# Two-layer encoder with feed-forward, windowed attention and depthwise convolution branches

A Trainium2 kernel in raw Bass, and a series of changes to it. Each change is traced through the code, then its result is given.

The kernel runs two layers, each a feed-forward block, a mix of attention and convolution, and a second feed-forward block, on activations kept on chip. SP streams weights through a ring of four `stage` slots, ACT and Pool or DVE split each slot into `w_hi` and `w_lo`, and PE accumulates the products of the split operands in PSUM banks. In the feed-forward blocks DVE scales and evicts the banks, keeps the residual in `x` and prepares `xs_hi` and `xs_lo` with the squares for the next normalisation. In the mix PE, ACT and DVE each walk the 32 attention units, with convolution work interleaved. Everything across engines, and same-engine reuse of data off PE, is ordered by counting semaphores such as `split`, `used`, `evicted`, `x_split` and `sq_added`.

## The inputs

The reference program's inputs, by name, type and shape:

~~~text
x: float32 [1, 512, 1024]
ffn1_norm: float32 [2, 1024]
ffn1_w_gate: float32 [2, 1024, 2816]
ffn1_w_up: float32 [2, 1024, 2816]
ffn1_w_down: float32 [2, 2816, 1024]
mix_norm: float32 [2, 1024]
w_in: float32 [2, 1024, 1792]
conv_w: float32 [2, 31, 512]
conv_b: float32 [2, 512]
conv_ln_g: float32 [2, 512]
conv_ln_b: float32 [2, 512]
attn_sink: float32 [2, 8]
out_norm_conv: float32 [2, 512]
out_norm_attn: float32 [2, 512]
w_out: float32 [2, 1024, 1024]
ffn2_norm: float32 [2, 1024]
ffn2_w_gate: float32 [2, 1024, 2816]
ffn2_w_up: float32 [2, 1024, 2816]
ffn2_w_down: float32 [2, 2816, 1024]
final_norm: float32 [1024]
~~~

## The kernel

This version passes the check below. Parts that the changes do not touch are left out, as marked.

~~~python
import math
from contextlib import ExitStack
import numpy as np
import concourse.bass as bass
from concourse import mybir
P = 128
D_MODEL, SEQ, DEPTH, D_FF = 1024, 512, 2, 2816
D_CONV, CONV_WIDTH, HEAD_DIM = 512, 31, 64
N_Q_HEADS, N_KV_HEADS = 8, 2
GROUP = N_Q_HEADS // N_KV_HEADS
CONV_PAD = CONV_WIDTH // 2
EPS = 1e-6
MASKED = 1e30
ND = D_MODEL // P
NF = D_FF // P
NC = D_CONV // P
NB = SEQ // P
RING = 4
LINE = 64
BANKS = 4
DOWN = (6, 6, 5, 5)
assert sum(DOWN) == NF
IN_TILES = ["g0", "a0", "g1", "a1", "g2", "a2", "g3", "a3", "k", "q0", "q1", "q2", "q3", "v"]
IN_SLOTS = [(t,) for t in range(12)] + [(12, 0), (12, 1), (13, 0), (13, 1)]
IN_BANKS = [0, 1, 4, 5]
SQUARE_BANKS = [4, 5, 6, 7]
ZERO_AHEAD, ZERO_BETWEEN = 16, 2
LOW_AT = 4
ZERO_SQUARE, ZERO_ROOT = 3, 1
BY_POOL = 2
FFN_SLOTS, MIX_SLOTS = 2 * NF + 4 * ND, 24
LAYER_SLOTS = 2 * FFN_SLOTS + MIX_SLOTS
FFN_TURNS, MIX_TURNS = 2 * NF, 24
LAYER_TURNS = 2 * FFN_TURNS + MIX_TURNS
OUT_A_TURN, OUT_C_TURN = 16, 24
SCALED = [t for t, name in enumerate(IN_TILES) if name[0] in "gkq"]
assert LAYER_SLOTS % RING == 0 and LAYER_TURNS % BANKS == 0
STATS = ["ffn1", "mix", "mean", "var", "attn", "conv", "ffn2"]
ROOTS = ["ffn1", "mix", "var", "attn", "conv", "ffn2"]
BY_TOKEN = ["var", "attn", "conv"]
G_MIX, G_FFN2, G_NEXT = 0, 8, 16
CONV_W = 24
CONV_B = CONV_W + NC * CONV_WIDTH
LN_G, LN_B, G_CONV, G_ATTN = CONV_B + 4, CONV_B + 8, CONV_B + 12, CONV_B + 16
SINK = CONV_B + 20
N_PAR = SINK + N_Q_HEADS
ALU = mybir.AluOpType
ACT = mybir.ActivationFunctionType
# ... lines 49 to 51 left out
def keys_of(b):
    first = max(0, b - 1)
    return first, min(NB, b + 2) - first
def slope(kv, c):
    return 2.0 ** (-8.0 * (kv * GROUP + c + 1) / N_Q_HEADS)
PROBS = 3
PT_SLOTS = 4
N_GROUPS = 2 * NB
N_UNITS = N_GROUPS * GROUP
UNITS = [(g, c) for g in range(N_GROUPS) for c in range(GROUP)]
LEAD = 3 * GROUP
SINK_AT = [0, 7, 15, 22]
DEN_IN = [0, 2, 4, 5]
RECIP_AT = [4, 13, 19, 24]
SPREAD_AT = [13, 21, 25, 31]
KEEP_AT = [14, 22, 26, 31]
EVICT_AT = [16, 22, 28, 32]
WEIGH_AT = {10: (0, 0), 11: (0, 1), 18: (1, 0), 19: (1, 1), 20: (1, 2), 26: (2, 0), 27: (2, 1), 28: (2, 2)}
# ... lines 70 to 78 left out
ATT = attention_turns()
ATT_BANK = [(6, 4, 5, 0)[k] if k < 4 else (6, 4, 5, 0)[k - 4] if k < 8 else (1, 6, 4, 5, 0)[(k - 8) % 5]
            for k in range(len(ATT))]
ATT_BANK[ATT["spread", NB - 1, 0]] = 6
TURNS = list(ATT)
ATT_BEFORE = [next((TURNS[j] for j in range(k - 1, -1, -1) if ATT_BANK[j] == ATT_BANK[k]), None)
              for k in range(len(ATT))]
V_TAPS = 21
P_TAPS = CONV_WIDTH - V_TAPS
V_ADDS = V_TAPS - 1
V_ORDER = ([(0, t) for t in range(1, 9)]
# ... lines 90 to 95 left out
V_NO = {tap: n for n, tap in enumerate(V_ORDER)}
MERGE_BEFORE = {(1, 13): 0, (2, 6): 1}
FIRST_TAP_AT = {1: 0, 3: 1, 7: 2, 9: 3}
V_SPREAD = [0, 3, 5, 6, 6, 7, 5, 6, 5, 6, 5, 6, 4, 2]
P_SPREAD = [0, 1, 3, 3, 3, 3, 3, 3, 3, 3, 3, 2, 2, 2]
LATE_PRODUCTS = range(0, 18, 3)
LATE_TAPS = [0] + [0, 1] * 5 + [1] * 7
assert len(V_NO) == NC * V_ADDS and sum(V_SPREAD) + 2 + sum(LATE_TAPS) == NC * V_ADDS
assert sum(P_SPREAD) + len(LATE_PRODUCTS) == NC * P_TAPS
def encoder(nc, xT, first_gain, params, w_gu, w_down, w_in, w_out, out):
    with ExitStack() as ctx:
        def sb(name, shape, dt=F32, stack=ctx, align=32):
            return stack.enter_context(nc.sbuf_tensor(name, shape, dt, align_bytes=align))
        def sem(name):
            return ctx.enter_context(nc.semaphore(name))
# ... lines 111 to 166 left out
        LN_BANK = [6, 3, 6, 2]
# ... lines 168 to 174 left out
        bank = [ctx.enter_context(nc.psum_tensor(f"bank{i}", [P, SEQ], F32)) for i in range(8)]
# ... lines 176 to 254 left out
        def slot_no(l, n):
            return l * LAYER_SLOTS + n
        def turn_no(l, n):
            return l * LAYER_TURNS + n
        def stat_no(l, name):
            return l * len(STATS) + STATS.index(name)
        def root_no(l, name):
            return l * len(ROOTS) + ROOTS.index(name)
        def sum_no(l, name):
            return l * 3 + ("ffn1", "mix", "ffn2").index(name)
        def spread_no(l, name):
            return l * len(BY_TOKEN) + BY_TOKEN.index(name)
        def scaled_no(l, t):
            return l * len(SCALED) + SCALED.index(t)
        def prep_no(l, which):
            return l * 3 + which
        def chunk(t, m):
            return t[:, m, :] if isinstance(m, int) else t[:, bass.ds(m, 1), :].rearrange("p o n -> p (o n)")
        def column(t, m):
            return t[:, m:m + 1] if isinstance(m, int) else t[:, bass.ds(m, 1)]
        FFNS = [(0, 0, 0, 0, "ffn1"), (FFN_SLOTS + MIX_SLOTS, FFN_TURNS + MIX_TURNS, NF, 2, "ffn2")]
        MIX_S, MIX_T = FFN_SLOTS, FFN_TURNS
        stat_bank = {"ffn1": side_bank, "mix": side_bank, "ffn2": side_bank, "attn": side_bank, "mean": bank[3], "var": bank[2], "conv": bank[3]}
        def square_bank(m):
            return bank[SQUARE_BANKS[(m - 1) % len(SQUARE_BANKS)]]
        def in_bank(t):
            return bank[IN_BANKS[t % BANKS]]
        def att_bank(turn, g, c):
            return bank[ATT_BANK[ATT[turn, g, c]]]
        V_SLOT = BANKS - 1
# ... lines 285 to 287 left out
            def load(l, n, r, src, width):
                sp.wait_ge(split, slot_no(l, n) + 1)
                sp.dma_start(stage[:, r, 0:width], src).then_inc(landed[r], 16)
# ... lines 291 to 324 left out
        def _(pool):
# ... lines 326 to 337 left out
            def low(l, n, r):
                pool.wait_ge(hi_made, slot_no(l, n) + 1)
                nc.gpsimd.tensor_tensor(w_lo[:, r, :], stage[:, r, :], w_hi[:, r, :].bitcast(F32),
                                        ALU.subtract).then_inc(split, 1)
# ... lines 342 to 348 left out
            def ffn_steps(l, base, next_prep, last):
                with pool.Fori(0, NF // 2) as i:
                    for j in range(4):
                        low(l, base + i * 4 + j + RING, j)
                at = base + 2 * NF
                for j in range(4):
                    low(l, at + RING + j, j)
                add_square(next_prep, 0, first=True)
                with pool.Fori(1, ND - 1) as m:
                    for j in range(4):
                        low(l, at + m * 4 + RING + j, j)
                    add_square(next_prep, m)
                if not last:
                    for j in range(4):
                        low(l, at + ND * 4 + j, j)
# ... lines 364 to 369 left out
            for l in range(DEPTH):
# ... lines 371 to 373 left out
                def mix_low(s):
                    low(l, MIX_S + s + RING, s % RING)
# ... lines 376 to 398 left out
                def add_channel(c):
# ... lines 400 to 402 left out
                    nc.gpsimd.tensor_tensor(channel_sum[:], y_conv[:, 0, :] if c == 1 else channel_sum[:],
                                            y_conv[:, c, :], ALU.add).then_inc(channels_added, 1)
                done = 0
                for t in range(12):
# ... lines 407 to 430 left out
                for s in range(4):
                    low(l, MIX_S + 16 + s + RING, s % RING)
                    for m in (2 * s, 2 * s + 1):
                        pool.wait_ge(evicted, turn_no(l, MIX_T + OUT_A_TURN + m) + 1 + BANKS)
                        nc.gpsimd.tensor_tensor(x[:, m, :], x[:, m, :], work[:, m % BANKS, :],
                                                ALU.add).then_inc(x_half, 1)
                for s in range(4):
                    for m in (2 * s, 2 * s + 1):
# ... lines 439 to 446 left out
        def _(act):
            def high(l, n, r, uses):
                act.wait_ge(landed[r], uses * 16 + 16)
                act.wait_ge(used, slot_no(l, n) + 1)
                nc.scalar.activation(w_hi[:, r, :], stage[:, r, :], ACT.Copy).then_inc(hi_made, 1)
            def uses_of(l, n, r):
                return l * (LAYER_SLOTS // RING) + n
            def root(l, name, by_token=False):
                act.wait_ge(stat_made, stat_no(l, name) + 1)
                act.wait_ge(rstd_made, root_no(l, name) + 1)
                to, source = (std_token[:], stat_bank[name][:, 0:NB]) if by_token else (std[:], stat_bank[name][:])
                count = D_CONV if name in ("attn", "var", "conv") else D_MODEL
                nc.scalar.activation(to, source, ACT.Sqrt, bias=eps[:], scale=1.0 / count).then_inc(std_made, 1)
            def high_sum(l, name):
                act.wait_ge(sq_added, (sum_no(l, name) + 1) * ND)
                nc.scalar.activation(sum_hi[:], sq_sum[:], ACT.Copy).then_inc(sum_high, 1)
            def square_last(prep):
                act.wait_ge(x_kept, (prep // 3 * 2 + prep % 3) * ND)
                nc.scalar.activation(side_bank[:], x[:, ND - 1, :], ACT.Square).then_inc(squared, 1)
            def ffn_steps(l, base, turns, name, last):
                if name == "ffn2" or l == 0:
                    high_sum(l, name)
                root(l, name)
                with act.Fori(0, NF // 2) as i:
                    for j in range(2):
                        f = i * 2 + j
                        high(l, base + f * 2 + RING, 2 * j, uses_of(l, base // RING + 1 + i, 0))
                        act.wait_ge(evicted, turn_no(l, turns + f * 2) + 1 + BANKS)
                        nc.scalar.activation(work[:, 2 * j, :], work[:, 2 * j, :], ACT.Silu).then_inc(silu_made, 1)
                        high(l, base + f * 2 + 1 + RING, 2 * j + 1, uses_of(l, base // RING + 1 + i, 0))
                at = base + 2 * NF
                def down(m, first, end):
                    for j in range(first, end):
                        high(l, at + m * 4 + RING + j, j, uses_of(l, at // RING + 1 + m, 0))
                with act.Fori(0, ND - 1) as m:
                    down(m, 0, RING)
                if not last:
                    down(ND - 1, 0, RING - 1)
                    square_last(prep_no(l, 1))
                    high_sum(l, "mix")
                    down(ND - 1, RING - 1, RING)
# ... lines 488 to 499 left out
            def square_x(m):
                to = square_bank(m) if m else sq_sum
                if m > len(SQUARE_BANKS):
                    act.wait_ge(sq_added, m - len(SQUARE_BANKS) + 1)
                nc.scalar.activation(to[:], x[:, m, :], ACT.Square).then_inc(squared, 1)
            square_x(0)
            act.wait_ge(hi_made, 1)
# ... lines 507 to 514 left out
            for l in range(DEPTH):
# ... lines 516 to 522 left out
                def mix_high(s):
                    high(l, MIX_S + s + RING, s % RING, uses_of(l, (MIX_S + s) // RING + 1, 0))
                def tile_ready(t):
                    act.wait_ge(evicted, turn_no(l, MIX_T + t) + 1 + BANKS)
                def scaled_ready(t):
                    act.wait_ge(scaled, scaled_no(l, t) + 1)
                def gate_tanh(t):
                    scaled_ready(t)
                    nc.scalar.activation(in_bank(t)[:], in_bank(t)[:], ACT.Tanh, scale=0.5).then_inc(tanh_made, 1)
                def high_qk(t, hi):
                    scaled_ready(t)
                    nc.scalar.activation(hi, in_bank(t)[:], ACT.Copy).then_inc(qk_hi, 1)
# ... lines 535 to 551 left out
                def keep_factors(b):
                    act.wait_ge(factors_spread, l * NB + b + 1)
                    if b:
                        act.wait_ge(o_evicted, l * NB + b)
                    nc.scalar.activation(token_factors[:], att_bank("spread", b, 0)[:], ACT.Copy).then_inc(factors_kept, 1)
                def products(first, count):
                    for n in range(first, first + count):
# ... lines 559 to 562 left out
                        if t and add >= 3:
                            act.wait_ge(tap_added, l * NC * (P_TAPS - 1) + add - 2)
                        to = y_conv[:, c, :] if t == 0 else product[add % 3][:]
                        nc.scalar.activation(to, glu[:, c, V_TAPS + t:V_TAPS + t + SEQ], ACT.Copy,
                                             scale=par[:, at:at + 1]).then_inc(tap_product, 1)
                def keep_turned(g, c):
                    n = keys_of(g // 2)[1]
                    act.wait_ge(turned, l * N_UNITS + g * GROUP + c + 1)
                    if g >= PT_SLOTS and c == 0:
                        act.wait_ge(o_made, l * NB + (g - PT_SLOTS) // 2 + 1)
                    src = att_bank("turned", g, c)[:, 0:n * P].rearrange("p (k q) -> p k q", q=P)
                    nc.scalar.activation(pt[:, g % PT_SLOTS, 0:n, c, :], src, ACT.Copy).then_inc(pt_made, 1)
                def first_tap(c):
                    tile_ready(2 * c + 1)
# ... lines 577 to 609 left out
                act.wait_ge(v_turned, l + 1)
                nc.scalar.activation(v[:], side_bank[:].rearrange("p (b d) -> p b d", d=P), ACT.Copy).then_inc(v_made, 1)
                for c in range(3):
                    exp_scores(2, c)
                def square_channels(c):
                    act.wait_ge(centred, l * NC + c + 1)
                    nc.scalar.activation(channel_squares[c], y_conv[:, c, :], ACT.Square).then_inc(y_squared, 1)
                def high_attention(c, half):
                    at = slice(half * SEQ // 2, (half + 1) * SEQ // 2)
                    nc.scalar.activation(xs_hi[:, c, at], y_attn[:, c, at], ACT.Copy,
                                         scale=par[:, G_ATTN + c:G_ATTN + c + 1]).then_inc(y_hi_made, 1)
                for u, (g, c) in enumerate(UNITS):
                    keep_turned(g, c)
                    if u in KEEP_AT:
                        keep_factors(KEEP_AT.index(u))
                    late = u + LEAD - 1
                    if late < N_UNITS:
                        exp_scores(*UNITS[late])
                    if u in LATE_PRODUCTS:
                        products(done, 1)
                        done += 1
                    if u in SINK_AT:
                        exp_sink(SINK_AT.index(u))
                    if 29 <= u < 32:
                        square_channels(u - 29)
# ... lines 635 to 645 left out
                for c in range(NC):
                    nc.scalar.activation(squares[:, c, :], y_attn[:, c, :], ACT.Square).then_inc(y_squared, 1)
                root(l, "var", by_token=True)
                def activate_channels(c):
# ... lines 650 to 659 left out
                def square_results(c):
                    own = bank[LN_BANK[c]][:]
                    act.wait_ge(y_split, l * 3 * NC + 2 * NC + c + 1)
                    nc.scalar.activation(own if c else channel_squares[0], own, ACT.Square).then_inc(y_squared, 1)
                root(l, "attn", by_token=True)
                mix_high(16)
# ... lines 666 to 674 left out
                for m in range(ND):
# ... lines 676 to 678 left out
                    nc.scalar.activation(xs_hi[:, m, :], new_x, ACT.Copy,
                                         scale=par[:, G_FFN2 + m:G_FFN2 + m + 1]).then_inc(x_hi_made, 1)
                    act.wait_ge(sq_added, prep_no(l, 2) * ND + max(m - 1, 0))
                    act.wait_ge(x_copied, l * ND + m + 1)
                    nc.scalar.activation(x_square[m % 2][:], x[:, m, :], ACT.Square).then_inc(squared, 1)
# ... lines 684 to 700 left out
        def _(dve):
# ... lines 702 to 717 left out
            nc.vector.tensor_tensor(dist[:], dist[:], dist_neg[:], ALU.max).then_inc(consts_v, 1)
            def split_x(prep, m, gain, gain_at):
                dve.wait_ge(x_hi_made, prep * ND + m + 1)
                nc.vector.scalar_tensor_tensor(chunk(xs_lo, m), chunk(x, m), column(gain, gain_at + m),
                                               chunk(xs_hi, m).bitcast(F32), ALU.mult,
                                               ALU.subtract).then_inc(x_split, 1)
            def low_sum(l, name):
                dve.wait_ge(sum_high, sum_no(l, name) + 1)
                nc.vector.tensor_tensor(sum_lo[:], sq_sum[:], sum_hi[:].bitcast(F32), ALU.subtract).then_inc(sum_split, 1)
            def recip(l, name):
                dve.wait_ge(std_made, root_no(l, name) + 1)
                nc.vector.reciprocal(rstd[:], std[:]).then_inc(rstd_made, 1)
            def rstd_ready(l, name):
                dve.wait_ge(rstd_made, root_no(l, name) + 2)
            def token_recip(l, name):
                dve.wait_ge(std_made, root_no(l, name) + 1)
                nc.vector.reciprocal(rstd_token[:, int(name != "var"), :], std_token[:]).then_inc(rstd_made, 1)
# ... lines 735 to 738 left out
            def tile_summed(l, slot):
                dve.wait_ge(used, slot_no(l, slot) + 1 + RING)
            def scale_tile(b, w, inc=1):
                nc.vector.tensor_tensor(work[:, w, :], bank[b][:], rstd[:], ALU.mult).then_inc(evicted, inc)
            def own(l, turn):
                dve.wait_ge(evicted, turn_no(l, turn) + 1 + BANKS)
            def ffn_steps(l, base, turns, h_base, prep, name, gain_at, last=False):
                low_sum(l, name)
                recip(l, name)
                with dve.Fori(0, NF // 2) as i:
                    rstd_ready(l, name)
                    for j in range(2):
                        f = i * 2 + j
                        h_no = l * 2 * NF + h_base + f
                        for part in (2 * j, 2 * j + 1):
                            tile_summed(l, base + i * 4 + part)
                            scale_tile(part, part)
                        own(l, turns + f * 2 + 1)
                        dve.wait_ge(silu_made, h_no + 1)
                        nc.vector.tensor_tensor(work[:, 2 * j + 1, :], work[:, 2 * j, :], work[:, 2 * j + 1, :],
                                                ALU.mult).then_inc(h_made, 1)
                        dve.wait_ge(h_made, h_no + 1)
                        nc.vector.tensor_scalar(chunk(h_hi, f), work[:, 2 * j + 1, :], 1.0, None,
                                                ALU.mult).then_inc(h_hi_made, 1)
                        dve.wait_ge(h_hi_made, h_no + 1)
                        nc.vector.tensor_tensor(chunk(h_lo, f), work[:, 2 * j + 1, :], chunk(h_hi, f).bitcast(F32),
                                                ALU.subtract).then_inc(h_split, 1)
                dve.wait_ge(par_landed, l * 16 + 16)
                for m in range(ND):
                    new_x, no = bank[m % BANKS][:], (2 * l + h_base // NF) * ND + m + 1
                    tile_summed(l, base + 2 * NF + m * 4 + 3)
                    nc.vector.scalar_tensor_tensor(new_x, new_x, 0.5, x[:, m, :], ALU.mult,
                                                   ALU.add).then_inc(x_summed, 1)
                    dve.wait_ge(x_summed, no)
                    if last and m == ND - 1:
                        dve.wait_ge(squared, prep * ND + ND)
                    nc.vector.tensor_copy(x[:, m, :], new_x).then_inc(x_kept, 1)
                    if last:
                        if m < ND - 1:
                            dve.wait_ge(x_kept, no)
                            dve.wait_ge(sq_added, prep * ND + m)
                            nc.vector.tensor_tensor(sq[:], new_x, x[:, m, :], ALU.mult).then_inc(squared, 1)
                        continue
                    nc.vector.tensor_scalar(xs_hi[:, m, :], new_x, par[:, gain_at + m:gain_at + m + 1], None,
                                            ALU.mult).then_inc(x_hi_made, 1)
                    if m < ND - 1:
                        dve.wait_ge(x_kept, no)
                        dve.wait_ge(sq_added, prep * ND + m)
                        nc.vector.tensor_tensor(sq[:], new_x, x[:, m, :], ALU.mult).then_inc(squared, 1)
                    else:
                        dve.wait_ge(sq_added, prep * ND + m)
                        dve.wait_ge(squared, prep * ND + m + 1)
                        nc.vector.tensor_tensor(sq_sum[:], sq_sum[:], side_bank[:], ALU.add).then_inc(sq_added, 1)
                    dve.wait_ge(x_hi_made, prep * ND + m + 1)
                    nc.vector.scalar_tensor_tensor(xs_lo[:, m, :], new_x, par[:, gain_at + m:gain_at + m + 1],
                                                   xs_hi[:, m, :].bitcast(F32), ALU.mult,
                                                   ALU.subtract).then_inc(x_split, 1)
            def high_x(m, gain, gain_at):
                nc.vector.tensor_scalar(chunk(xs_hi, m), chunk(x, m), column(gain, gain_at + m), None,
                                        ALU.mult).then_inc(x_hi_made, 1)
            dve.wait_ge(landed[0], 16)
            nc.vector.tensor_scalar(w_hi[:, 0, :], stage[:, 0, :], 1.0, None, ALU.mult).then_inc(hi_made, 1)
            for m in range(ND):
                if m == LOW_AT:
                    dve.wait_ge(hi_made, 1)
                    nc.vector.tensor_tensor(w_lo[:, 0, :], stage[:, 0, :], w_hi[:, 0, :].bitcast(F32),
                                            ALU.subtract).then_inc(first_low, 1)
                split_x(0, m, gain0, 0)
            for m in range(1, ND):
                dve.wait_ge(squared, m + 1)
                if m > 1:
                    dve.wait_ge(sq_added, m)
                nc.vector.tensor_tensor(sq_sum[:], sq_sum[:], square_bank(m)[:],
                                        ALU.add).then_inc(sq_added, 2 if m == 1 else 1)
            for l in range(DEPTH):
                ffn_steps(l, 0, 0, 0, prep_no(l, 1), "ffn1", G_MIX)
                def turn(t):
                    return MIX_T + t
                def in_summed(t):
                    tile_summed(l, MIX_S + (t if t < 12 else 13 + 2 * (t - 12)))
# ... lines 819 to 823 left out
                def own_tile(t):
                    own(l, turn(t))
# ... lines 826 to 945 left out
                def add_channel_squares(c):
# ... lines 947 to 949 left out
                    nc.vector.tensor_tensor(channel_squares[0], channel_squares[0], channel_squares[c],
                                            ALU.add).then_inc(squares_added, 1)
                def split_attention(c, half):
                    at = slice(half * SEQ // 2, (half + 1) * SEQ // 2)
                    dve.wait_ge(y_hi_made, l * 3 * NC + half * NC + c + 1)
                    nc.vector.scalar_tensor_tensor(xs_lo[:, c, at], y_attn[:, c, at],
                                                   par[:, G_ATTN + c:G_ATTN + c + 1],
                                                   xs_hi[:, c, at].bitcast(F32), ALU.mult,
                                                   ALU.subtract).then_inc(y_split, 1)
                def centre(c):
                    nc.vector.scalar_tensor_tensor(y_conv[:, c, :], stat_bank["mean"][:], -1.0 / D_CONV,
                                                   y_conv[:, c, :], ALU.mult, ALU.add).then_inc(centred, 1)
                for u, (g, c) in enumerate(UNITS):
                    if u + LEAD < N_UNITS:
# ... lines 964 to 969 left out
                        taps(done, LATE_TAPS[u])
                        done += LATE_TAPS[u]
                    if u in RECIP_AT:
                        reciprocals(RECIP_AT.index(u))
                    if u in EVICT_AT:
                        normalise(EVICT_AT.index(u))
                    if u == len(LATE_TAPS):
                        merge(3)
                        dve.wait_ge(taps_merged, l * NC + NC)
                        dve.wait_ge(channels_added, l * (NC - 1) + NC - 2)
                        nc.vector.tensor_tensor(channel_sum[:], channel_sum[:], y_conv[:, NC - 1, :],
                                                ALU.add).then_inc(channels_added, 1)
                    if u == 24:
                        dve.wait_ge(stat_made, stat_no(l, "mean") + 1)
                    if 24 <= u < 28:
                        centre(u - 24)
                    if u == 31:
                        for i in range(NC):
                            split_attention(i, 0)
                assert done == NC * V_ADDS, done
                def out_a(m):
                    if m >= BANKS:
                        dve.wait_ge(x_half, l * ND + m - BANKS + 1)
                    out_summed(16, m)
                    nc.vector.tensor_tensor(work[:, m % BANKS, :], in_bank(m)[:], rstd[:],
                                            ALU.mult).then_inc(evicted, 1)
                def scale_channels(c):
                    dve.wait_ge(y_squared, l * 3 * NC + c + 1)
                    nc.vector.tensor_tensor(y_conv[:, c, :], y_conv[:, c, :], stat_bank["var"][:],
                                            ALU.mult).then_inc(ln_scaled, 1)
                def add_result_squares(n):
                    for c in range(1, NC):
# ... lines 1002 to 1005 left out
                        of = bank[LN_BANK[c]][:] if n else squares[:, c, :]
                        nc.vector.tensor_tensor(to, to, of, ALU.add).then_inc(result_added, 1)
                normalise(NB - 1)
                add_channel_squares(1)
# ... lines 1010 to 1055 left out
            token_recip(DEPTH, "ffn1")
            dve.wait_ge(x_kept, DEPTH * 2 * ND)
            dve.wait_ge(spread, spread_no(DEPTH, "var") + 1)
            for m in range(BY_POOL, ND):
                nc.vector.scalar_tensor_tensor(result[:, m, :], x[:, m, :], par[:, G_NEXT + m:G_NEXT + m + 1],
                                               side_bank[:], ALU.mult, ALU.mult).then_inc(result_v, 1)
        @block.tensor
        def _(pe):
# ... lines 1064 to 1068 left out
            def weights(r, i):
                at = slice(i * P, (i + 1) * P)
                return w_hi[:, r, at], w_lo[:, r, at]
            def take(l, n):
                pe.wait_ge(split, slot_no(l, n) + 1 + RING)
            def open_bank(l, turn):
                pe.wait_ge(evicted, turn_no(l, turn) + 1)
            def statistic(name, of):
                nc.tensor.matmul(stat_bank[name][:], ones[:], of, start=True, stop=True).then_inc(stat_made, 1)
            def x_statistic(l, name):
                pe.wait_ge(sum_split, sum_no(l, name) + 1)
                every = ones_r[:]
                nc.tensor.matmul(stat_bank[name][:], every, sum_hi[:], start=True, stop=False)
                nc.tensor.matmul(stat_bank[name][:], every, sum_lo[:], start=False, stop=True).then_inc(stat_made, 1)
            def sum_tokens(to, of):
                for b in range(NB):
                    last = nc.tensor.matmul(to[:, b:b + 1], of[:, b * P:(b + 1) * P], ones[:, 0:1],
                                            start=True, stop=True)
                last.then_inc(stat_made, 1)
            def spread_factors(l, name, to=None):
                pe.wait_ge(rstd_made, root_no(l, name) + 2)
                to, factors = to or stat_bank[name], rstd_token[:, int(name != "var"), :]
# ... lines 1091 to 1093 left out
                last.then_inc(spread, 1)
            def model_tile(l, n, r, turn, b, prep=None, part=(0, ND), between=None):
                first, end = part
                take(l, n)
                if first == 0:
                    open_bank(l, turn)
                    if prep is not None:
                        pe.wait_ge(x_split, prep * ND + BANKS + 1)
                for k in range(first, end):
                    if prep is not None:
                        pe.wait_ge(x_split, prep * ND + k + 1)
                    last = triple(bank[b][:], *weights(r, k - first), xs_hi[:, k, :], xs_lo[:, k, :], k == 0,
                                  k == ND - 1)
                    if k == end - 1:
                        last.then_inc(used, 1)
                    if between and k in between:
                        between[k]()
            def add_zeros(to, count, start):
                for n in range(count):
                    nc.tensor.matmul(to[:, 0:P], zero[:].to_broadcast([P, P]), ident[:], start=start, stop=start)
            def first_tiles(turn):
                def high_high(j, k):
                    if j == 0:
                        pe.wait_ge(x_hi_made, k + 1)
                    nc.tensor.matmul(bank[j][:], weights(j, k)[0], xs_hi[:, k, :], start=k == 0, stop=False)
                def high_low(j, k):
                    if j == 0:
                        pe.wait_ge(x_split, k + 1)
                    nc.tensor.matmul(bank[j][:], weights(j, k)[0], xs_lo[:, k, :], start=False, stop=False)
                def low_high(j, k):
                    last = nc.tensor.matmul(bank[j][:], weights(j, k)[1], xs_hi[:, k, :], start=False, stop=k == ND - 1)
                    if k == ND - 1:
                        last.then_inc(used, 1)
                open_bank(0, turn)
                pe.wait_ge(small_made, 1)
                add_zeros(bank[0], ZERO_AHEAD, True)
                pe.wait_ge(hi_made, 1)
                for k in range(ND):
                    high_high(0, k)
                    if k == LOW_AT:
                        pe.wait_ge(first_low, 1)
                        for done in range(LOW_AT):
                            low_high(0, done)
                    high_low(0, k)
                    if k < LOW_AT:
                        add_zeros(bank[0], ZERO_BETWEEN, False)
                    else:
                        low_high(0, k)
                open_bank(0, turn + 1)
                pe.wait_ge(hi_made, 2)
                for k in range(ND):
                    high_high(1, k)
                    high_low(1, k)
                take(0, 1)
                for k in range(ND):
                    low_high(1, k)
            def ffn_steps(l, base, turns, h_base, prep, name, next_prep):
                first = l == 0 and name == "ffn1"
                if first:
                    first_tiles(turns)
                for j in range(2 * int(first), 4):
                    model_tile(l, base + j, j, turns + j, j, prep if j == 0 else None,
                               between={5 if first else 4: lambda: x_statistic(l, name)} if j == 2 else None)
                with pe.Fori(1, NF // 2) as i:
                    for j in range(4):
                        model_tile(l, base + i * 4 + j, j, turns + i * 4 + j, j)
                for m in range(ND):
                    if m < BANKS:
                        open_bank(l, turns + 2 * NF + m)
                    else:
                        bank_left = squared if l == DEPTH - 1 and name == "ffn2" else x_split
                        pe.wait_ge(bank_left, next_prep * ND + m - BANKS + 1)
                    f = 0
                    for n, count in enumerate(DOWN):
                        take(l, base + 2 * NF + m * 4 + n)
                        pe.wait_ge(h_split, l * 2 * NF + h_base + f + count)
                        for k in range(count):
                            last = triple(bank[m % BANKS][:], *weights(n, k), h_hi[:, f, :], h_lo[:, f, :], f == 0,
                                          f == NF - 1)
                            f += 1
                        last.then_inc(used, 1)
            pe.wait_ge(consts_v, 1)
            pe.wait_ge(consts_p, 3)
            for l in range(DEPTH):
                ffn_steps(l, 0, 0, 0, prep_no(l, 0), "ffn1", prep_no(l, 1))
                def in_tile(t, between=None):
                    model_tile(l, MIX_S + t, t % RING, MIX_T + t, IN_BANKS[t % BANKS], prep_no(l, 1) if t == 0 else None,
                               between=between)
                def half_tile(t, half):
                    s = 12 + 2 * (t - 12) + half
                    model_tile(l, MIX_S + s, s % RING, MIX_T + t, IN_BANKS[t % BANKS], part=(4 * half, 4 * half + 4))
                def tile_taken(t):
                    pe.wait_ge(evicted, turn_no(l, MIX_T + t) + 1 + BANKS)
                def bank_taken(k):
                    if ATT_BEFORE[k] is None:
# ... lines 1189 to 1195 left out
                def scores(g, c):
# ... lines 1197 to 1205 left out
                    nc.tensor.matmul(to, q_lo[:, c, q], k_hi[:, kv, keys], start=False,
                                     stop=True).then_inc(scored, 1)
                def turn_weights(g, c):
                    n = keys_of(g // 2)[1]
# ... lines 1210 to 1216 left out
                def weigh_values(b, i):
                    first, n = keys_of(b)
                    pe.wait_ge(pt_made, l * N_UNITS + (b + 1) * 2 * GROUP)
                    if b:
                        pe.wait_ge(o_evicted, l * NB + b)
                    for kv in range(N_KV_HEADS):
                        rows = slice(HEAD_DIM * kv, HEAD_DIM * (kv + 1))
                        last = nc.tensor.matmul(side_bank[rows, :], v[:, first + i, rows],
                                                pt[:, (2 * b + kv) % PT_SLOTS, i, :, :].rearrange("p c q -> p (c q)"),
                                                start=i == 0, stop=i == n - 1, tile_position=(0, HEAD_DIM * kv))
                    if i == n - 1:
                        last.then_inc(o_made, 1)
                def spread_denominators(b):
                    pe.wait_ge(r_den_made, l * NB + b + 1)
                    bank_taken(ATT["spread", b, 0])
                    for c in range(GROUP):
                        for kv in range(N_KV_HEADS):
                            rows = slice(HEAD_DIM * kv, HEAD_DIM * (kv + 1))
                            last = nc.tensor.matmul(att_bank("spread", b, 0)[rows, c * P:(c + 1) * P],
                                                    r_den[:, 2 * b + kv, c:c + 1].to_broadcast([P, HEAD_DIM]),
                                                    ident[:], start=True, stop=True, tile_position=(0, HEAD_DIM * kv))
                    last.then_inc(factors_spread, 1)
                def out_tile(first_slot, m, hi, lo, done, between):
                    s = first_slot + m // 2
                    for c in range(NC):
# ... lines 1242 to 1247 left out
                        if (m, c) in between:
                            between[m, c]()
                def attention_tiles(between):
                    take(l, MIX_S + 16)
                    for half in range(2):
# ... lines 1253 to 1264 left out
                    for m in range(2, ND):
# ... lines 1266 to 1268 left out
                        out_tile(16, m, xs_hi, xs_lo, 0, between)
                def channel_tiles(between):
                    for m in range(ND):
                        if m % 2 == 0:
                            take(l, MIX_S + 20 + m // 2)
                        if m >= BANKS:
                            pe.wait_ge(x_split, prep_no(l, 2) * ND + m - BANKS + 1)
                        else:
                            open_bank(l, MIX_T + OUT_C_TURN + m)
                        out_tile(20, m, y_hi, y_lo, 2 * NC, between)
                def channel_mean():
                    pe.wait_ge(channels_added, (l + 1) * (NC - 1))
                    statistic("mean", channel_sum[:])
                def channel_variance():
                    pe.wait_ge(squares_added, (l + 1) * (NC - 1))
                    sum_tokens(stat_bank["var"], channel_squares[0])
                def attention_statistic():
                    pe.wait_ge(result_added, (l * 2 + 1) * (NC - 1))
                    sum_tokens(stat_bank["attn"], squares[:, 0, :])
                def conv_statistic():
                    pe.wait_ge(result_added, (l + 1) * 2 * (NC - 1))
                    sum_tokens(stat_bank["conv"], channel_squares[0])
                in_tile(0)
                in_tile(1, {0: lambda: x_statistic(l, "mix")})
                for t in range(2, 12):
                    in_tile(t)
                half_tile(12, 0)
                half_tile(12, 1)
                pe.wait_ge(k_padded, l * 5 + 5)
                for c in range(3):
                    scores(0, c)
                half_tile(13, 0)
                scores(0, 3)
                scores(1, 0)
                scores(1, 1)
                half_tile(13, 1)
# ... lines 1305 to 1307 left out
                tile_taken(13)
                pe.wait_ge(std_made, root_no(l, "mix") + 1)
                for b in range(NB):
                    last = nc.tensor.transpose(side_bank[:, b * P:(b + 1) * P], work[:, V_SLOT, b * P:(b + 1) * P],
                                               ident[:])
                last.then_inc(v_turned, 1)
                for c in range(1, GROUP):
                    scores(2, c)
                for u, (g, c) in enumerate(UNITS):
                    turn_weights(g, c)
                    if u + LEAD < N_UNITS:
                        scores(*UNITS[u + LEAD])
                    if u == 0:
                        pe.wait_ge(v_made, l + 1)
                    if u in WEIGH_AT:
                        weigh_values(*WEIGH_AT[u])
                    if u in SPREAD_AT:
                        spread_denominators(SPREAD_AT.index(u))
                    if u == 22:
                        channel_mean()
                for i in range(keys_of(NB - 1)[1]):
                    weigh_values(NB - 1, i)
                attention_tiles({(2, 1): lambda: spread_factors(l, "var"),
                                 (2, 2): attention_statistic, (3, 0): lambda: spread_factors(l, "attn")})
                channel_tiles({(0, 1): conv_statistic, (1, 2): lambda: spread_factors(l, "conv")})
                pe.wait_ge(x_split, prep_no(l, 2) * ND + ND - 2)
                ffn_steps(l, FFN_SLOTS + MIX_SLOTS, FFN_TURNS + MIX_TURNS, NF, prep_no(l, 2), "ffn2", prep_no(l, 3))
            for of in (sq_sum, sq):
                if of is sq_sum:
                    pe.wait_ge(sq_added, (DEPTH * 3 + 1) * ND - 1)
                else:
                    add_zeros(bank[0], ZERO_SQUARE, True)
                    pe.wait_ge(squared, (DEPTH * 3 + 1) * ND)
                for b in range(NB):
                    last = nc.tensor.matmul(side_bank[:, b:b + 1], of[:, b * P:(b + 1) * P], ones[:, 0:1],
# ... lines 1343 to 1347 left out
def by_partition(v):
    return v.reshape(v.shape[0], -1, P).transpose(0, 2, 1)
# ... lines 1350 to 1355 left out
def heads_paired(v, axis):
    shape = v.shape
    v = v.reshape(*shape[:axis], N_KV_HEADS, GROUP, HEAD_DIM, *shape[axis + 1:])
    return v.swapaxes(axis, axis + 1).reshape(shape)
def kernel(**inputs):
# ... lines 1361 to 1372 left out
    def gate_up(ffn):
        both = np.stack([tiles_of(a[f"{ffn}_w_gate"], P), tiles_of(a[f"{ffn}_w_up"], P)], axis=2)
        return both.reshape(DEPTH, 2 * NF, P, 8 * P)
# ... lines 1376 to 1396 left out
    args = [nc.dram_tensor(k, v.shape, mybir.dt.from_np(v.dtype), kind="ExternalInput").ap()
            for k, v in arrays.items()]
    out = nc.dram_tensor("out", (D_MODEL, SEQ), F32, kind="ExternalOutput").ap()
# ... lines 1400 to 1403 left out
~~~

## The check

Each version is built for the chip and then run in the instruction-level simulator with its race detector on. The run must end, and the outputs must be finite and agree with the reference within bounds. A version can fail by a data race (a PSUM bank conflict among them), a semaphore race, a deadlock, NaN or inf, wrong values, a read of memory that it has not written, or a refusal by the build. The simulator fills memory that was never written with NaN and refuses most reads of bytes that still belong to an earlier tile.

## Change 1, to the kernel above

~~~diff
--- before.py
+++ after.py
@@ -979,10 +979,10 @@
                         dve.wait_ge(channels_added, l * (NC - 1) + NC - 2)
                         nc.vector.tensor_tensor(channel_sum[:], channel_sum[:], y_conv[:, NC - 1, :],
                                                 ALU.add).then_inc(channels_added, 1)
-                    if u == 24:
+                    if u == 28:
                         dve.wait_ge(stat_made, stat_no(l, "mean") + 1)
-                    if 24 <= u < 28:
-                        centre(u - 24)
+                    if 28 <= u < 32:
+                        centre(u - 28)
                     if u == 31:
                         for i in range(NC):
                             split_attention(i, 0)
@@ -1111,6 +1111,9 @@
             def add_zeros(to, count, start):
                 for n in range(count):
                     nc.tensor.matmul(to[:, 0:P], zero[:].to_broadcast([P, P]), ident[:], start=start, stop=start)
+            def add_spare(count):
+                for n in range(count):
+                    nc.tensor.matmul(bank[4][:], w_hi[:, 0, 0:P], xs_hi[:, 0, :], start=True, stop=True)
             def first_tiles(turn):
                 def high_high(j, k):
                     if j == 0:
~~~

The change moves DVE's wait for the mean and its four `centre` calls from units 24–27 to units 28–31, and defines a PE helper `add_spare`. Two things are to be checked: whether each `centred` count that ACT awaits in `square_channels` can arrive without DVE needing later ACT work, and whether `stat_bank["mean"]` keeps the mean in `bank[3]` until `centre(3)` has read it.

`EVICT_AT[2]` is 28 and the `normalise` line stands above the mean's wait. DVE's order is now `normalise(2)`, the wait and `centre(0)` in unit 28, then one `centre` in each of units 29, 30 and 31, with `split_attention` after the last. ACT awaits `centred` 1, 2 and 3 of the layer in its units 29, 30 and 31. The inputs of `normalise(2)` come earlier: `keep_factors(2)` stands in ACT's unit 26, and `weigh_values(2, 2)` in PE's unit 28 needs the layer's `pt_made` 24, from ACT's unit 23. PE issues the mean at unit 22. No `centred` count needs ACT work behind its own wait.

The mean lies in `bank[3]`. `ATT_BANK` names only banks 0, 1, 4, 5 and 6. `LN_BANK[1]` and `stat_bank["conv"]` reuse bank 3 after the variance. `channel_variance` needs three `squares_added`, the last of which takes in `channel_squares[3]`, written after `centred` 4. Hence `centre(3)` has read the mean by then. `add_spare` is defined and never called, so it issues nothing.

Verdict: it passes the check.

Result: the version passed the check.

## Change 2, to the kernel above

~~~diff
--- before.py
+++ after.py
@@ -1153,7 +1153,7 @@
                     first_tiles(turns)
                 for j in range(2 * int(first), 4):
                     model_tile(l, base + j, j, turns + j, j, prep if j == 0 else None,
-                               between={5 if first else 4: lambda: x_statistic(l, name)} if j == 2 else None)
+                               between={4: lambda: x_statistic(l, name)} if j == 2 else None)
                 with pe.Fori(1, NF // 2) as i:
                     for j in range(4):
                         model_tile(l, base + i * 4 + j, j, turns + i * 4 + j, j)
@@ -1323,7 +1323,7 @@
                         weigh_values(*WEIGH_AT[u])
                     if u in SPREAD_AT:
                         spread_denominators(SPREAD_AT.index(u))
-                    if u == 22:
+                    if u == 28:
                         channel_mean()
                 for i in range(keys_of(NB - 1)[1]):
                     weigh_values(NB - 1, i)
~~~

The change issues the first "ffn1" `x_statistic` after `k == 4` instead of `k == 5` of tile 2, and issues `channel_mean` at `u == 28` instead of `u == 22`. Two things are to be checked: whether `sum_split` can reach its count with PE stopped at `k == 4`, and whether PE can reach `u == 28` while DVE waits at `u == 24` for the mean's `stat_made`.

`model_tile` raises `used` only at `k == end - 1`, here k = 7. Between k = 4 and k = 5 of tile 2 lies one `triple` without an increment, so every other engine sees the same counts at either stop. `sum_split` comes from `low_sum`, behind `high_sum(0, "ffn1")`, which ACT issues before its loop of `high` calls and which needs `sq_added` 8. DVE's first additions supply 2 + 6 = 8. `first_tiles` has already waited for `x_split` 8, so DVE is past its split loop. The count arrives.

DVE's wait at unit 24 holds back four `centre` calls, `normalise(2)` in unit 28 and `split_attention` in unit 31; `reciprocals(3)` stands before it. ACT first awaits `centred` in unit 29. The third `o_evicted` is awaited by `keep_factors(3)` in ACT's unit 31 and by `weigh_values(3, i)` after PE's loop. PE's block 2 calls need two, and `normalise(1)` stands at unit 22. DVE's part of `channels_added` is issued at unit 18. PE therefore reaches unit 28 and releases DVE.

Verdict: it passes the check.

Result: the version passed the check.

## Change 3, to the kernel above

~~~diff
--- before.py
+++ after.py
@@ -461,8 +461,8 @@
                 act.wait_ge(sq_added, (sum_no(l, name) + 1) * ND)
                 nc.scalar.activation(sum_hi[:], sq_sum[:], ACT.Copy).then_inc(sum_high, 1)
             def square_last(prep):
-                act.wait_ge(x_kept, (prep // 3 * 2 + prep % 3) * ND)
-                nc.scalar.activation(side_bank[:], x[:, ND - 1, :], ACT.Square).then_inc(squared, 1)
+                act.wait_ge(x_summed, (prep // 3 * 2 + prep % 3) * ND)
+                nc.scalar.activation(side_bank[:], bank[(ND - 1) % BANKS][:], ACT.Square).then_inc(squared, 1)
             def ffn_steps(l, base, turns, name, last):
                 if name == "ffn2" or l == 0:
                     high_sum(l, name)
@@ -773,6 +773,10 @@
                     if last and m == ND - 1:
                         dve.wait_ge(squared, prep * ND + ND)
                     nc.vector.tensor_copy(x[:, m, :], new_x).then_inc(x_kept, 1)
+                    if m == ND - 1 and not last:
+                        dve.wait_ge(sq_added, prep * ND + m)
+                        dve.wait_ge(squared, prep * ND + m + 1)
+                        nc.vector.tensor_tensor(sq_sum[:], sq_sum[:], side_bank[:], ALU.add).then_inc(sq_added, 1)
                     if last:
                         if m < ND - 1:
                             dve.wait_ge(x_kept, no)
@@ -785,10 +789,6 @@
                         dve.wait_ge(x_kept, no)
                         dve.wait_ge(sq_added, prep * ND + m)
                         nc.vector.tensor_tensor(sq[:], new_x, x[:, m, :], ALU.mult).then_inc(squared, 1)
-                    else:
-                        dve.wait_ge(sq_added, prep * ND + m)
-                        dve.wait_ge(squared, prep * ND + m + 1)
-                        nc.vector.tensor_tensor(sq_sum[:], sq_sum[:], side_bank[:], ALU.add).then_inc(sq_added, 1)
                     dve.wait_ge(x_hi_made, prep * ND + m + 1)
                     nc.vector.scalar_tensor_tensor(xs_lo[:, m, :], new_x, par[:, gain_at + m:gain_at + m + 1],
                                                    xs_hi[:, m, :].bitcast(F32), ALU.mult,
~~~

The change makes `square_last` read the last chunk from `bank[(ND - 1) % BANKS]` after `x_summed` instead of from `x` after `x_kept`, and moves DVE's last `sq_sum` addition ahead of the last `xs_hi` write. Two things are to be checked: whether the `x_summed` threshold covers the write of that chunk, and whether ACT's read of that bank ends before PE writes the bank again.

For `prep_no(0, 1)` = 1 the threshold is (0 * 2 + 1) * 8 = 8. DVE's `scalar_tensor_tensor` at m = 7 writes `new_x`, which is `bank[3]`, and raises `x_summed` to 8. The threshold covers that write.

The moved addition waits for ACT's `squared`; the last `xs_hi` and `xs_lo` follow, and the latter raises `x_split`. PE's next tile 0 waits for `prep * ND + 8` of it at k = 7, so a later PE write to bank 3 comes after ACT's read.

DVE itself remains. Behind `dve.wait_ge(x_summed, no)`, with `no` = 8, it issues `nc.vector.tensor_copy(x[:, m, :], new_x)`, a read of bank 3. ACT's Square is released by the same count 8 and reads the same bank on all 128 partitions. The copy raises `x_kept`, which `square_last` no longer awaits, and DVE's wait for `squared` stands after the copy. Nothing orders the two reads. The Trainium skill's PSUM page counts two reading engines in one bank and quadrant as a collision that returns wrong data, so a chip is harmed too.

Verdict: it fails with a data race.

Result: the version failed with a data race.

~~~text
PsumBankConflict: PSUM bank conflict (core 0): Activation READ(bank3) and the earlier DVE READ(bank3) both use PSUM bank 3, partitions 0-31, and nothing orders them: the earlier instruction is DVE instruction #181 and engine Activation is only synchronized with DVE instructions through #180. Two engines may not access one 2048-byte PSUM bank within the same 32-partition quadrant at the same time, reads included and whether or not their bytes overlap (here partitions 0-127 on DVE and 0-127 on Activation): the bank is one single-ported RAM per partition and the hardware does not arbitrate. On trn2 the NEFF runs to completion and NRT reports TRAINIUM_NC_ERROR_TYPE_PSUM_COLLISION (NRT_EXEC_COMPLETED_WITH_ERR, code 1004), a colliding read can return corrupted data and a colliding Activation or DVE write is mostly dropped; measured for every pairing of a PE write, an Activation read or write and a DVE read or write in one block, clean across quadrants and across banks. Order the two with a semaphore wait, or put them on different banks. (neuron-cc's scheduler fences such pairs, in a pass concourse does not run; Tile serializes the accesses to each PSUM bank.)
[cut]
~~~
